# A change to a kernel

A Trainium2 kernel in raw Bass. Each change is traced through the code before it is run; then its result is given, and at the end why.

## The inputs

From the reference program:

~~~python
D_MODEL = 1024
BATCH = 1
SEQ = 256
DEPTH = 2
DEC_BATCH = 8
DEC_SEQ = 1
PAST_LEN = 2048
PAGE_SIZE = 128
MIX_WIDTH = D_MODEL
BRANCH = MIX_WIDTH // 4
S5_CH = 16
S5_GROUPS = BRANCH // S5_CH
S5_STATE = 64
HG_HEADS = 4
HG_DK = BRANCH // HG_HEADS
HG_DV = BRANCH // HG_HEADS
GLA_HEADS = 4
GLA_DK = BRANCH // (2 * GLA_HEADS)
GLA_DV = BRANCH // GLA_HEADS
GLA_LOWRANK = 16
GLA_TAU = 16.0
RET_HEADS = 4
RET_DK = BRANCH // (2 * RET_HEADS)
RET_DV = BRANCH // RET_HEADS
GATED_CHUNK = 16
RET_CHUNK = 64
ROPE_BASE = 10000.0
EPS = 1e-6
SPLIT_WIDTHS = (BRANCH, BRANCH,
                BRANCH, BRANCH, BRANCH, BRANCH,
                GLA_HEADS * GLA_DK, GLA_HEADS * GLA_DK, BRANCH, GLA_LOWRANK, BRANCH,
                RET_HEADS * RET_DK, RET_HEADS * RET_DK, BRANCH, BRANCH)
N_IN = sum(SPLIT_WIDTHS)
kernel_name = 'hybrid_s5_hgrn2_gla_retnet_step'
~~~

The reference program's inputs, by name, type and shape:

~~~text
x_prompt: float32 [1, 256, 1024]
x_sample: float32 [8, 1, 1024]
state_s5_re: float32 [2, 8, 16, 64]
state_s5_im: float32 [2, 8, 16, 64]
state_hgrn: float32 [2, 8, 4, 64, 64]
state_gla: float32 [2, 8, 4, 32, 64]
state_ret: float32 [2, 8, 4, 32, 64]
norm_w: float32 [2, 1024]
final_norm_w: float32 [1024]
w_in: float32 [2, 1024, 3088]
w_out: float32 [2, 1024, 1024]
s5_lam_re: float32 [2, 16, 64]
s5_lam_im: float32 [2, 16, 64]
s5_log_step: float32 [2, 16]
s5_b_re: float32 [2, 16, 64, 16]
s5_b_im: float32 [2, 16, 64, 16]
s5_c_re: float32 [2, 16, 16, 64]
s5_c_im: float32 [2, 16, 16, 64]
s5_d: float32 [2, 256]
s5_w_glu: float32 [2, 256, 256]
hgrn_lb_logits: float32 [2, 256]
hgrn_norm_w: float32 [2, 256]
gla_w_gate_up: float32 [2, 16, 128]
gla_b_gate: float32 [2, 128]
gla_norm_w: float32 [2, 256]
ret_norm_w: float32 [2, 256]
~~~

## The kernel

This version passes the check below. Parts that the changes do not touch are left out, as marked.

~~~python
from contextlib import ExitStack
from math import factorial
import numpy as np
import concourse.bass as bass
from concourse import mybir
F32 = mybir.dt.float32
I32 = mybir.dt.int32
ALU = mybir.AluOpType
ACT = mybir.ActivationFunctionType
P = 128
DEPTH = 2
D = 1024
KT = D // P
TP = 256
NS = 8
TT = TP + NS
NCH = 25
NZ = 8
NP = NCH - NZ
BL = 32
NB = TP // BL
NL = 5
SL = 4
SC = TP // SL
S5T = 8
NPW = SL + 1
KH = KT // 2
RING = 12
EPS = 1e-6
LN2_HI, LN2_LO = 0.693359375, -2.12194440e-4
# ... lines 31 to 39 stand in the diff
     DEPTH * S5T]).tolist()
_CW = [("m64", 2), ("m32", 4), ("m2", 2), ("gamma", 1), ("mult", NPW + SC),
       ("ident", P), ("rot", P),
       ("cos", TT), ("sin", TT), ("kdec", TP), ("decay", 4 * TP),
       ("pair", P), ("sel_a", P), ("sel_b", P), ("mean64", P), ("rev", P), ("eye64", 64)]
CST_PARTS = ("m64", "ident", "cos", "decay")
CW = {}
_at = 0
for _n, _w in _CW:
    CW[_n] = (_at, _at + _w)
    _at += _w
CN = _at
CST_AT = [CW[_n][0] for _n in CST_PARTS] + [CN]
def constants():
# ... lines 54 to 62 left out
    half = 16
    rot = np.zeros((P, P))
    for i in p:
        if i % 32 < half:
            rot[i + half, i] = -1.0
        else:
            rot[i - half, i] = 1.0
# ... lines 70 to 77 left out
    t["mult"] = np.tile(np.concatenate([np.arange(NPW), np.arange(SC)])[None, :], (P, 1))
    pos = np.arange(TT)
    pos = np.where(pos < TP, pos, 2048).astype(np.float32)
    inv = (np.float32(10000.0) ** (-np.arange(half, dtype=np.float32) / np.float32(half))).astype(np.float32)
    ang = (pos[None, :] * inv[p % 32 % half][:, None]).astype(np.float32).astype(np.float64)
# ... lines 83 to 95 left out
def build(nc, xt, w_in, w_out, par_d, s5m, w_glu, w_up, s5_in, hg_in, gla_in, ret_in, cst, msk,
          y_out, s5p_out, hgp_out, glap_out, retp_out, s5s_out, hgs_out, glas_out, rets_out):
    with ExitStack() as ctx:
        def sb(name, *shape, dt=F32):
            return ctx.enter_context(nc.sbuf_tensor(name, [P, *shape], dt))
        def sem(name):
            return ctx.enter_context(nc.semaphore(name))
        x = sb("x", KT, TT)
        wring = sb("wring", RING, KH, P)
# ... lines 105 to 121 left out
        lr_t, rstd = u[:, 0, :], u[:, 1, :]
# ... lines 123 to 143 left out
        ss = sb("ss", 4, NS, 64)
        f4 = sb("f4", 4, NS)
        k4 = sb("k4", 4, NS)
        qs_hg = sb("qs_hg", 2, NS, 2)
        qs_gr = sb("qs_gr", 2, NS, 4)
# ... lines 149 to 154 left out
        sincos = sb("sincos", 2, LS, NPW)
# ... lines 156 to 179 left out
        sv = [lev[:, 512 * i:512 * i + 512] for i in range(4)]
        NY = S5T * (NS + SC)
        yb, yt2 = lev[:, 3072:3072 + NY], lev[:, 3072 + NY:3072 + 2 * NY]
        yg = u
        wg = s5m_t[:, 0:2, :, :].rearrange("p a s c -> p (a s c)").rearrange("p (k m c) -> p k m c", k=2, m=2)
        wup = sb("wup", DEPTH, P)
        glu = rqm
        pr = [ctx.enter_context(nc.psum_tensor(f"pr{i}", [P, 512], F32)) for i in range(3)]
        wk = ctx.enter_context(nc.psum_tensor("wk", [P, 5, 512], F32))
        def c(name):
            return cs[:, CW[name][0]:CW[name][1]]
        x_in = [sem(f"x_in{i}") for i in range(2)]
# ... lines 192 to 198 stand in the diff
        s5s_used, s5f_ready, r2_used = (sem(n) for n in ("s5s_used", "s5f_ready", "r2_used"))
        ss_in = sem("ss_in")
        out_sem = sem("out_sem")
        sum_ready, diag_used = sem("sum_ready"), sem("diag_used")
        half_done = sem("half_done")
        ms_done, proj_done, lrup_done, s5v_done, diag_done, lvl_done, tr_done, kv_done = (
            sem(n) for n in ("ms_done", "proj_done", "lrup_done", "s5v_done", "diag_done", "lvl_done", "tr_done", "kv_done"))
        rot_done, rsc_done, y_done, vb_done, o_done, rst_done, so_done, glu_done = (
            sem(n) for n in ("rot_done", "rsc_done", "y_done", "vb_done", "o_done", "rst_done", "so_done", "glu_done"))
        mean_done, var_done, out_done, gtr_done, kt_done = (
            sem(n) for n in ("mean_done", "var_done", "out_done", "gtr_done", "kt_done"))
        act_step, sq_ready, rstd_ready, chunk_evac, l_ready, k3_ready, eb_ready, qh_ready, tr_evac = (
            sem(n) for n in ("act_step", "sq_ready", "rstd_ready", "chunk_evac", "l_ready", "k3_ready", "eb_ready", "qh_ready", "tr_evac"))
        gtr_evac, sin_ready, y_evac, tanh_ready, glu_tanh, osq_ready, ors_ready, lb_act, lb2_act = (
            sem(n) for n in ("gtr_evac", "sin_ready", "y_evac", "tanh_ready", "glu_tanh", "osq_ready", "ors_ready", "lb_act", "lb2_act"))
        dve_step, h_ready, t_ready, ls_ready, tree_ready, op_ready, lvl_used = (
            sem(n) for n in ("dve_step", "h_ready", "t_ready", "ls_ready", "tree_ready", "op_ready", "lvl_used"))
        lb_ready, ph_ready, tab_ready, tmat_ready, u_ready, s5v_used, s_ready, qk_ready = (
            sem(n) for n in ("lb_ready", "ph_ready", "tab_ready", "tmat_ready", "u_ready", "s5v_used", "s_ready", "qk_ready"))
        s3_ready, rqm_ready, attr_ready, kvb_ready, ss_ready, tin_ready, yg_ready, vb_used, ym_ready = (
            sem(n) for n in ("s3_ready", "rqm_ready", "attr_ready", "kvb_ready", "ss_ready", "tin_ready", "yg_ready", "vb_used", "ym_ready"))
        o_ready, mean_used, mix_ready, out_used, fin_ready, st_ready, lm_ready, zero_ready = (
            sem(n) for n in ("o_ready", "mean_used", "mix_ready", "out_used", "fin_ready", "st_ready", "lm_ready", "zero_ready"))
        pool_step, bb_ready, ca_ready, fs_ready, vd_ready, q4_ready, s5s_part, set_ready = (
            sem(n) for n in ("pool_step", "bb_ready", "ca_ready", "fs_ready", "vd_ready", "q4_ready", "s5s_part", "set_ready"))
        def chain(eng, steps):
            last = [None, {}]
            def step(ins, signal=None):
                s = signal if signal is not None else steps
                n = last[1].get(s.name, 0) + 1
                last[1][s.name] = n
                ins.then_inc(s, 1)
                last[0] = (s, n)
            def settle():
                eng.wait_ge(*last[0])
# ... lines 234 to 244 left out
        def ring_free(eng, layer, i):
            i -= 3
            if i < 0:
                layer, i = layer - 1, i + USES
            if layer < 0:
                return
            if i < NCH:
                eng.wait_ge(chunk_evac, layer * NCH + i + 1)
            elif i < NCH + 2:
                eng.wait_ge(mean_used, layer * 2 + i - NCH + 1)
            elif i < NCH + 8:
                t = i - NCH - 2
                eng.wait_ge(ors_ready, layer * 8 + t + (1 if t < 4 else 2))
            else:
                eng.wait_ge(out_used, layer * KT + i - NCH - 8 + 1)
        def half_used(eng, j):
# ... lines 261 to 263 left out
            if j % 2 == 0:
                eng.wait_ge(half_done, j // 2 + 1)
            elif i < NCH:
                eng.wait_ge(proj_done, before * NCH + i + 1)
# ... lines 268 to 271 left out
        def ring_bank(layer, i):
            return pr[(layer * USES + i) % 3]
        block = ctx.enter_context(nc.Block())
        @block.sync
        def _(sp):
            def const(i):
                part = slice(CST_AT[i], CST_AT[i + 1])
                sp.dma_start(cs[:, part], cst[:, part]).then_inc(cst_in[i], 16)
            for i in range(2):
                half = slice(KT // 2 * i, KT // 2 * (i + 1))
                sp.dma_start(x[:, half, :], xt[:, half, :]).then_inc(x_in[i], 16)
            use = 0
            def chunk(src):
                nonlocal use
                for half in (slice(0, KH), slice(KH, KT)):
                    half_used(sp, use - RING)
                    sp.dma_start(wring[:, use % RING, :, :], src[:, half]).then_inc(w_in_sem[use % RING], 16)
                    use += 1
            for layer in range(DEPTH):
# ... lines 291 to 297 stand in the diff
                    if layer == 0 and i == 5:
                        sp.dma_start(s5i[:, :, :, :, :], s5_in).then_inc(small_in, 16)
                        sp.dma_start(masks[:, :, :], msk).then_inc(small_in, 16)
                    if layer == 0 and i in (7, 9):
                        const(2 if i == 7 else 3)
                    if i == 11:
                        if layer:
                            sp.wait_ge(state_out, 16 * 8 * layer)
                            sp.wait_ge(so_done, layer)
                        sp.dma_start(ss[:, 0:2, :, :], hg_in[layer]).then_inc(ss_in, 16)
                        sp.dma_start(ss[:, 2, :, :], gla_in[layer]).then_inc(ss_in, 16)
                        sp.dma_start(ss[:, 3, :, :], ret_in[layer]).then_inc(ss_in, 16)
                    if i == NCH - 3:
                        sp.wait_ge(bb_ready, layer + 1)
                        sp.wait_ge(ca_ready, layer + 1)
                        sp.dma_start(wg, w_glu[layer]).then_inc(wg_in, 16)
                for i in range(KT):
                    chunk(w_out[layer, i])
                    if i == 3 and layer + 1 < DEPTH:
                        sp.wait_ge(glu_done, layer + 1)
                        sp.dma_start(s5m_t[:, :, :, :], s5m[layer + 1]).then_inc(s5m_in, 16)
                    if i == 4:
                        sp.wait_ge(s5f_ready, layer + 1)
                        sp.wait_ge(s3_ready, layer + 1)
                        sp.wait_ge(ss_ready, layer + 1)
                        sp.wait_ge(st_ready, layer + 1)
                    if i >= 4:
                        states = ((s5p_out[layer], s5f[:, :, :]), (s5s_out[layer], s5n[:, :, :, :]),
                                  (hgp_out[layer], s3[:, 0:2, NB, :]), (glap_out[layer], s3[:, 2, NB, :]),
                                  (retp_out[layer], retf[:, :]), (hgs_out[layer], ss[:, 0:2, :, :]),
                                  (glas_out[layer], ss[:, 2, :, :]), (rets_out[layer], ss[:, 3, :, :]))
                        for dst, src in states[2 * (i - 4):2 * (i - 4) + 2]:
                            sp.dma_start(dst, src).then_inc(state_out, 16)
            sp.wait_ge(state_out, 16 * 8 * DEPTH)
            for k in range(0, KT, 2):
                sp.wait_ge(fin_ready, k + 2)
                sp.dma_start(y_out[:, k:k + 2, :], h[:, k:k + 2, :]).then_inc(out_sem, 16)
            sp.wait_ge(out_sem, 16 * KT // 2)
        @block.tensor
        def _(pe):
            use = [0]
            def product(layer, i, done, operand):
                ring_free(pe, layer, i)
                act_in = h if done is proj_done else zs
                for half in range(2):
                    slot = use[0] % RING
                    pe.wait_ge(w_in_sem[slot], 16 * (use[0] // RING + 1))
                    use[0] += 1
                    for n in range(KH):
                        k = KH * half + n
                        if operand is not None:
                            part_ready(pe, operand, k)
                        mm = nc.tensor.matmul(ring_bank(layer, i)[:, 0:TT], wring[:, slot, n, :], act_in[:, k, :],
                                              start=(k == 0), stop=(k == KT - 1))
                    mm.then_inc(done if half else half_done, 1)
            def mean_square(n):
                if n:
                    pe.wait_ge(sum_ready, n)
                    nc.tensor.matmul(wk[:, 0, 0:TT], ones_d[:, :], h[:, 0, :], start=True, stop=False)
                    pe.wait_ge(sq_ready, n * KT + KT)
                    nc.tensor.matmul(wk[:, 0, 0:TT], ones_d[:, :], h[:, KT - 1, :], start=False, stop=True).then_inc(ms_done, 1)
                    return
                for k in range(KT):
                    pe.wait_ge(sq_ready, k + 1)
                    mm = nc.tensor.matmul(wk[:, 0, 0:TT], ones_d[:, :], h[:, k, :], start=(k == 0), stop=(k == KT - 1))
# ... lines 363 to 373 stand in the diff
                pe.wait_ge(attr_ready, layer + 1)
                for r in range(4):
                    for n in range(4):
                        src = (bb_re, bb_im)[r // 2][:, 4 * (r % 2) + n, :, :]
                        mm = nc.tensor.transpose(wk[:, r, P * n:P * n + P], src.rearrange("p j c -> p (j c)"), c("ident"))
                    mm.then_inc(gtr_done, 1)
            def s5_response(layer):
                pe.wait_ge(ca_ready, layer + 1)
                pe.wait_ge(tr_evac, layer * 6 + 6)
                for pair in range(S5T // 2):
                    for n, s in ((n, pair + 4 * half) for n in range(2) for half in range(2)):
                        b, ca = ((bb_re, ca_re), (bb_im, ca_im))[n]
                        mm = nc.tensor.matmul(wk[32 * (s // 4):32 * (s // 4) + 32, 4, P * (s % 4):P * (s % 4) + P], b[:, s, 0, :],
                                              ca[:, s, 0:SL, :].rearrange("p j c -> p (j c)"),
                                              start=(n == 0), stop=(n == 1))
                mm.then_inc(kt_done, 1)
            def s5_inputs(layer):
                pe.wait_ge(u_ready, layer + 1)
                pe.wait_ge(gtr_evac, layer * 4 + 4)
                for n in range(2):
                    for s in range(S5T):
                        a = (NS + SC) * (s % 4)
                        mm = nc.tensor.matmul(wk[:, 2 * n + s // 4, a:a + NS + SC], gtr[:, n, s, :], ub[:, s, 0:NS + SC],
                                              start=True, stop=True)
                mm.then_inc(s5v_done, 1)
            def s5_outputs(layer, n):
# ... lines 400 to 405 left out
                for s in range(4 * n, 4 * n + 4):
# ... lines 407 to 410 left out
                    mm = nc.tensor.matmul(dst, ca_im[:, s, 1:NPW, :].rearrange("p j c -> p (j c)"), si[:, s, :],
                                          start=False, stop=True)
                mm.then_inc(y_done, 1)
            def diagonal(layer):
# ... lines 415 to 420 left out
                for t in range(2):
                    mm = nc.tensor.matmul(wk[:, t, TP:2 * TP], c("pair")[64 * t:64 * t + 64, :], qk[64 * t:64 * t + 64, 2, 0:TP], start=True, stop=True)
                mm.then_inc(diag_done, 1)
            def level(layer, n):
                pe.wait_ge(op_ready, layer * (NL + 1) + n + 1)
                if n == 0:
                    pe.wait_ge(chunk_evac, layer * NCH + C_GK + 1)
# ... lines 428 to 430 left out
                groups = [slice(64 * r, 64 * r + 64) for r in range(2)]
                for blk in range(2):
                    S, T = slice(P * blk, P * blk + P), slice((64 >> n) * blk, (64 >> n) * blk + (64 >> n))
                    for t in range(2):
                        a = P * t + 64 * blk
                        for r, rows in enumerate(groups):
                            nc.tensor.matmul(wk[:, 2 * (n % 2) + r, a:a + 64], k3[rows, t, S], right[rows, t, T, :],
                                             start=True, stop=True)
                    for r, rows in enumerate(groups):
                        out = wk[:, 2 * (n % 2) + r, TP:2 * TP].rearrange("p (g b t) -> p g b t", g=2, b=2)[:, :, blk, :]
                        mm = nc.tensor.matmul(out, k3[rows, 2, S], right[rows, 2:4, T, :], start=True, stop=True)
                mm.then_inc(lvl_done, 1)
            def turn(layer, r, tiles):
# ... lines 444 to 448 left out
                for n, t in enumerate(tiles):
                    mm = nc.tensor.transpose(wk[:, 4, P * n:P * n + P], t, c("ident"))
                mm.then_inc(tr_done, 1)
            def block_states(layer):
# ... lines 453 to 456 left out
                for blk in range(2):
                    for t in range(2):
                        for j in range(4):
                            rows = slice(32 * j, 32 * j + 32)
                            for hh in range(2):
                                cols = slice(64 * hh, 64 * hh + 64)
                                nc.tensor.matmul(wk[cols, j, (3 * blk + t) * 64:(3 * blk + t) * 64 + 64],
                                                 ket[rows, blk, t, cols], vt[rows, blk, t, cols], start=True, stop=True)
                    for j in range(4):
                        rows = slice(32 * j, 32 * j + 32)
                        for hd in range(4):
                            mm = nc.tensor.matmul(wk[32 * hd:32 * hd + 32, j, (3 * blk + 2) * 64:(3 * blk + 2) * 64 + 64],
                                                  ket[rows, blk, 2, 32 * hd:32 * hd + 32],
                                                  vt[rows, blk, 2 + hd // 2, 64 * (hd % 2):64 * (hd % 2) + 64],
                                                  start=True, stop=True)
                mm.then_inc(kv_done, 1)
            def rotate(layer):
                pe.wait_ge(chunk_evac, layer * NCH + C_RK + 1)
                pe.wait_ge(lvl_used, layer * NL + NL)
                for n in range(2):
                    mm = nc.tensor.matmul(wk[:, 2 + n, 0:TT], c("rot"), r2[:, n, :], start=True, stop=True)
                mm.then_inc(rot_done, 1)
            def ret_scores(layer):
                pe.wait_ge(rqm_ready, layer + 1)
                pe.wait_ge(s3_ready, layer + 1)
                for hd in (0, 2, 1, 3):
                    rows = slice(64 * (hd // 2), 64 * (hd // 2) + 64)
                    nc.tensor.matmul(wk[:, hd, 0:TP], r2[rows, 1, 0:P], rqm[rows, hd % 2, 0:TP], start=True, stop=True)
                for hd in (0, 2, 1, 3):
                    rows = slice(64 * (hd // 2), 64 * (hd // 2) + 64)
                    mm = nc.tensor.matmul(wk[:, hd, TP:384], r2[rows, 1, P:TP], rqm[rows, hd % 2, P:TP], start=True, stop=True)
                mm.then_inc(rsc_done, 1)
            def sample_v(layer, n):
                pe.wait_ge(vd_ready, layer * 3 + n + 1)
                if n == 0:
                    pe.wait_ge(s5v_used, layer + 1)
                    for t in range(2):
                        mm = nc.tensor.matmul(wk[:, t, :], c("mean64"), vd[:, t, :], start=True, stop=True)
                else:
                    for t in range(2):
                        mm = nc.tensor.matmul(wk[:, 1 + n, :], c(("sel_a", "sel_b")[t]), vd[:, t, :],
                                              start=(t == 0), stop=(t == 1))
                mm.then_inc(vb_done, 1)
            def gated_outputs(layer, kind):
# ... lines 501 to 504 left out
                heads = [slice(0, 64), slice(64, 128)]
                for t in range(2):
                    vtile = 2 * kind + t
                    for blk in range(2):
                        for hh, rows in enumerate(heads):
                            nc.tensor.matmul(wk[rows, kind, TP * t + P * blk:TP * t + P * blk + P],
                                             vt[:, blk, vtile, rows],
                                             att[:, hh if kind == 0 else t, t if kind == 0 else 2 + hh, blk, :],
                                             start=(t == 0 and blk == 0), stop=False, skip_group_check=True)
                    for b in range(1, NB):
                        for hh, rows in enumerate(heads):
                            st = s3[:, t if kind == 0 else 2, b, :]
                            q = qh[:, 4 * kind + 2 * t + hh, BL * b:BL * b + BL]
                            mm = nc.tensor.matmul(wk[rows, kind, TP * t + BL * b:TP * t + BL * b + BL], st, q,
                                                  start=False, stop=(t == 1 and b == NB - 1), skip_group_check=True)
                mm.then_inc(o_done, 1)
            def ret_outputs(layer):
                heads = [slice(0, 64), slice(64, 128)]
                for t in range(2):
                    for hh, rows in enumerate(heads):
                        nc.tensor.matmul(wk[rows, 2, TP * t:TP * t + TP], vt[:, 0, 4 + t, rows], attr[:, 2 * t + hh, 0:TP],
                                         start=(t == 0), stop=False, skip_group_check=True)
                    for hh, rows in enumerate(heads):
                        mm = nc.tensor.matmul(wk[rows, 2, TP * t + P:TP * t + TP], vt[:, 1, 4 + t, rows],
                                              attr[:, 2 * t + hh, TP:384], start=False, stop=(t == 1), skip_group_check=True)
                mm.then_inc(o_done, 1)
                for blk in range(2):
                    mm = nc.tensor.matmul(wk[:, 3, 0:TP], krt[:, blk, :],
                                          vt[:, blk, 4:6, :].rearrange("p a c -> p (a c)"), start=(blk == 0), stop=(blk == 1))
                mm.then_inc(rst_done, 1)
            def sample_outputs(layer, part):
                pe.wait_ge(ss_ready, layer + 1)
# ... lines 537 to 551 stand in the diff
                pe.wait_ge(yg_ready, layer + 1)
                pe.wait_ge(wg_in, 16 * (layer + 1))
                pe.wait_ge(o_ready, layer * 4 + 2)
                for m in range(2):
                    for k in range(2):
                        mm = nc.tensor.matmul(wk[:, m, 0:TT], wg[:, k, m, :], yg[:, k, :],
                                              start=(k == 0), stop=(k == 1))
                mm.then_inc(glu_done, 1)
            def ret_means(layer):
                pe.wait_ge(o_ready, layer * 4 + 4)
                for t in range(2):
                    i = NCH + t
                    ring_free(pe, layer, i)
                    nc.tensor.matmul(ring_bank(layer, i)[:, 0:TT], c("mean64"), o[:, 4 + t, :], start=True, stop=True)\
                        .then_inc(mean_done, 1)
            def head_norms(layer):
                for t in range(6):
                    i = NCH + 2 + t
                    ring_free(pe, layer, i)
                    pe.wait_ge(osq_ready, layer * 2 + (1 if t < 4 else 2))
                    nc.tensor.matmul(ring_bank(layer, i)[:, 0:TT], c("mean64"), osq[:, t, :], start=True, stop=True)\
                        .then_inc(var_done, 1)
            def project_out(layer, m):
                product(layer, NCH + 8 + m, out_done, 2 * layer + 1 if m == 0 else None)
            pe.wait_ge(zero_ready, 1)
# ... lines 577 to 584 stand in the diff
                    if i == C_GV1:
                        if layer == 0:
                            pe.wait_ge(cst_in[1], 16)
                        pe.wait_ge(chunk_evac, layer * NCH + C_I1 + 1)
                        turn(layer, 0, [v[:, t, P * b:P * b + P] for b in range(2) for t in range(2)])
                    if i == C_RQ:
                        pe.wait_ge(chunk_evac, layer * NCH + C_GV1 + 1)
                        turn(layer, 1, [v[:, 2 + t, P * b:P * b + P] for b in range(2) for t in range(2)])
                    if i == C_RK:
                        pe.wait_ge(op_ready, (layer + 1) * (NL + 1))
                        turn(layer, 2, [k3[:, t, 0:P] for t in range(3)])
                        turn(layer, 3, [k3[:, t, P:TP] for t in range(3)])
# ... lines 597 to 626 left out
                project(layer, NCH - 1)
# ... lines 628 to 635 left out
        def _(act):
# ... lines 637 to 642 left out
            def rsqrt_of(src, dst, signal):
                step(fn(dst, src, ACT.Ln, bias=EPS))
# ... lines 645 to 657 left out
            def evac(layer, i, dst, scale=1.0):
                act.wait_ge(proj_done, layer * NCH + i + 1)
                m = dst.shape[0]
                step(fn(dst, ring_bank(layer, i)[0:m, 0:TT], ACT.Copy, scale=scale), chunk_evac)
# ... lines 662 to 717 left out
            def silu(layer, i):
                act.wait_ge(proj_done, layer * NCH + i + 1)
                step(fn(zs[:, i - NP, :], ring_bank(layer, i)[:, 0:TT], ACT.Silu), chunk_evac)
            def s5_evac(layer, n):
                act.wait_ge(y_done, layer * 2 + n + 1)
                step(fn(yb[:, NY // 2 * n:NY // 2 * n + NY // 2], wk[:, 4, 0:NY // 2], ACT.Copy), y_evac)
            act.dma_start(parm[:, :], par_d).then_inc(par_in, 16)
            act.dma_start(cs[:, 0:CST_AT[1]], cst[:, 0:CST_AT[1]]).then_inc(cst_in[0], 16)
            use_logs()
            for layer in range(DEPTH):
                norm(layer)
                if layer == 0:
# ... lines 730 to 737 stand in the diff
                keys(layer)
                evac(layer, C_Q1, q3[:, 1, :])
                evac(layer, C_GQ, q3[:, 2, :], 32 ** -0.5)
                decays(layer)
                evac(layer, C_GK, k3[:, 2, :])
                evac(layer, C_I0, v[:, 0, :])
                evac(layer, C_I1, v[:, 1, :])
                evac(layer, C_GV0, v[:, 2, :])
                evac(layer, C_GV1, v[:, 3, :])
                turned(layer, 0, vt[:, :, 0:2, :])
                evac(layer, C_RQ, r2[:, 0, :])
                turned(layer, 1, vt[:, :, 2:4, :])
                evac(layer, C_RK, r2[:, 1, :])
# ... lines 751 to 753 left out
                evac(layer, C_RV0, v[:, 4, :])
                evac(layer, C_RV1, v[:, 5, :])
                evac(layer, C_U0, u[:, 0, :])
                use_silu()
                turned(layer, 4, vt[:, :, 4:6, :])
                evac(layer, C_U1, u[:, 1, :])
                turned(layer, 5, krt[:, :, :])
                for i in range(NP, NCH):
# ... lines 762 to 767 left out
                    if i == NP + 1:
                        act.wait_ge(angles_ready, layer + 1)
# ... lines 770 to 774 left out
                for tiles in (range(0, 4), range(4, 6)):
                    for t in tiles:
                        act.wait_ge(var_done, layer * 6 + t + 1)
                        step(fn(rs[:, t, :], ring_bank(layer, NCH + 2 + t)[:, 0:TT], ACT.Ln, bias=EPS), ors_ready)
                    settle()
                    part = rs[:, tiles.start:tiles.stop, :]
                    step(fn(part, part, ACT.Exp, scale=-0.5), ors_ready)
            norm(DEPTH)
        @block.vector
        def _(dve):
            step, settle = chain(dve, dve_step)
            tt, ts, stt, cp = (nc.vector.tensor_tensor, nc.vector.tensor_scalar,
# ... lines 787 to 804 left out
            def accurate_exp(dst, src, tmp):
                r, k, q = tmp
                step(ts(r, src, -87.0, 88.0, ALU.max, ALU.min))
# ... lines 808 to 812 left out
                for part in (LN2_HI, LN2_LO):
                    step(stt(out=r, in0=k, scalar=-part, in1=r, op0=ALU.mult, op1=ALU.add))
# ... lines 815 to 825 left out
            def s5_phases():
                lr, li = par(Q_LR, LS), par(Q_LI, LS)
                accurate_exp(sw[:, 0, :], par(Q_LS, LS), [sw[:, n, :] for n in (1, 2, 3)])
                step(tt(sw[:, 1, :], lr, sw[:, 0, :], ALU.mult))
                step(tt(sw[:, 2, :], li, sw[:, 0, :], ALU.mult))
                settle()
                step(tt(mag[:, :, :], sw[:, 1, :].unsqueeze(2).to_broadcast([P, LS, NPW]),
                        c("mult")[:, 0:NPW].unsqueeze(1).to_broadcast([P, LS, NPW]), ALU.mult))
                settle()
                flat = mag[:, :, :].rearrange("p s m -> p (s m)")
                accurate_exp(flat, flat, [z[:, :, :].rearrange("p s m -> p (s m)") for z in (are, aim, mtmp)])
                step(ts(sw[:, 2, :], sw[:, 2, :], 1.0 / (2 * np.pi), None, ALU.mult))
                settle()
                step(ts(sw[:, 3, :], sw[:, 2, :], MAGIC, MAGIC, ALU.add, ALU.subtract))
                settle()
                step(tt(sw[:, 2, :], sw[:, 2, :], sw[:, 3, :], ALU.subtract))
                settle()
                step(ts(sw[:, 3, :], sw[:, 2, :], float(SL), None, ALU.mult))
                settle()
                step(ts(sw[:, 4, :], sw[:, 3, :], MAGIC, MAGIC, ALU.add, ALU.subtract))
                settle()
                step(tt(turn4[:, :], sw[:, 3, :], sw[:, 4, :], ALU.subtract))
                settle()
                s5_turns(sw[:, 2, :], c("mult")[:, 0:NPW], sinp, cosp, None)
            def accurate_sines():
                x1 = sincos[:, :, :, :].rearrange("p a s m -> p (a s m)")
                x2, q = (z[:, 0:x1.free_size()] for z in (turns, turnr))
                step(ts(x1, x1, 2 * np.pi, None, ALU.mult))
                settle()
                step(tt(x2, x1, x1, ALU.mult))
                settle()
                series = [(-1.0) ** (k // 2) / factorial(k) for k in range(19, 1, -2)]
                step(ts(q, x2, series[0], None, ALU.mult))
                for term in series[1:]:
                    settle()
                    step(stt(out=q, in0=q, scalar=term, in1=x2, op0=ALU.add, op1=ALU.mult))
                settle()
                step(stt(out=x1, in0=q, scalar=1.0, in1=x1, op0=ALU.add, op1=ALU.mult))
                settle()
            def s5_turns(turn, mult, dst_sin, dst_cos, signal):
                n, m = turn.free_size(), mult.free_size()
                t, r = (z[:, 0:n * m].rearrange("p (s m) -> p s m", s=n) for z in (turns, turnr))
# ... lines 868 to 877 left out
            def s5_chunk_angles(layer):
                if layer:
                    settle()
                s5_turns(turn4[:, S5T * layer:S5T * layer + S5T], c("mult")[:, NPW:], sinc, cosc, angles_ready)
# ... lines 882 to 912 left out
            def s5_c(layer, part):
                L = slice(S5T * layer, S5T * layer + S5T)
# ... lines 915 to 921 left out
                if part == 0:
# ... lines 923 to 932 left out
            def s5_b(layer, part):
                L = slice(S5T * layer, S5T * layer + S5T)
# ... lines 935 to 938 left out
                dst, first, second, op = ((bb_re, b_r, b_i, ALU.subtract), (bb_im, b_i, b_r, ALU.add))[part]
# ... lines 940 to 942 left out
                step(tt(dst, dst, bb_t, op), bb_ready if part else None)
            def s5_within(layer):
# ... lines 945 to 947 left out
                step(cp(m4[:, :, :], mag[:, S5T * layer:S5T * layer + S5T, SL:SL + 1].to_broadcast([P, S5T, SC])))
# ... lines 949 to 951 left out
                for q in range(4):
                    for half in range(2):
                        src = wk[32 * half:32 * half + 32, 4, :].rearrange("p (s m) -> p s m", s=4)[:, :, 0:32 * (q + 1)]
                        step(cp(qrt(tmat, q)[:, 4 * half:4 * half + 4, 32 * (3 - q):P], src))
# ... lines 956 to 959 left out
            def s5_relay(layer):
# ... lines 961 to 963 left out
                for a in range(4):
                    src = qrt(u, a)[:, :, 0:TP].rearrange("p t (k j) -> p t k j", j=SL)
                    for q in range(4):
                        dst = qrt(ub, q)[:, :, NS:NS + SC].rearrange("p (t s) k -> p t s k", t=2)[:, :, a, :]
                        step(cp(dst, src[:, :, :, 3 - q]))
                    for n, dst in enumerate((qrt(ub, 3)[:, :, NS + SC:], qrt(ub, 0)[:, :, 0:NS])):
                        step(cp(dst.rearrange("p (t s) k -> p t s k", t=2)[:, :, a, :], qrt(u, a)[:, :, TP:TT]),
# ... lines 971 to 1011 left out
            def gate(layer):
# ... lines 1013 to 1025 left out
                src = x3[:, :, 0:TP]
                for n in range(1, NL + 1):
                    pair = src.rearrange("p g (n w) -> p g n w", w=2)
                    src = block_decays(n)
                    step(tt(src, pair[:, :, :, 0], pair[:, :, :, 1], ALU.add), tree_ready if n == NL else None)
                    settle()
            def level_operands(layer, n):
                if n == 0:
                    dve.wait_ge(eb_ready, layer * 2 + 1)
                    dve.wait_ge(chunk_evac, layer * NCH + C_GQ + 1)
# ... lines 1036 to 1048 left out
                for g in range(2):
                    part = slice(2 * g, 2 * g + 2)
                    left = dec[:, 2:3, :, 0:1] if g else dec[:, 0:2, :, 0:1]
                    step(tt(q[:, part, :, 1, :], q[:, part, :, 1, :], left.to_broadcast([P, 2, TP // (2 * h), h]), ALU.mult),
                         op_ready if g else None)
            def level_scores(layer, n):
# ... lines 1055 to 1059 left out
                for g in range(2):
                    part = slice((TP >> n) * g, (TP >> n) * g + (TP >> n))
                    step(nc.vector.copy_predicated(out[:, :, part], mk, data[:, :, part]), lvl_used if g else None)
# ... lines 1063 to 1068 left out
            def carry(layer):
# ... lines 1070 to 1074 left out
                for b in range(NB):
# ... lines 1076 to 1081 left out
                    else:
                        step(cp(s3[:, :, 1, :], kv))
# ... lines 1084 to 1101 left out
            def sample_states(layer):
# ... lines 1103 to 1116 left out
                fl = ss[:, :, :, :].rearrange("p a b c -> p (a b c)")
                step(tt(fl, fl, kvb, ALU.add), ss_ready)
            def gather_outputs(layer):
                dve.wait_ge(vd_ready, layer * 3 + 3)
                for kind in range(3):
                    dve.wait_ge(o_done, layer * 3 + kind + 1)
                    dst, src = o[:, 2 * kind:2 * kind + 2, 0:TP], wk[:, kind, :].rearrange("p (t n) -> p t n", t=2)
                    step(tt(dst, src, dst, ALU.add) if kind < 2 else cp(dst, src), o_ready)
                dve.wait_ge(rst_done, layer + 1)
                if layer:
                    dve.wait_ge(state_out, 16 * 8 * layer)
                for hd in range(4):
                    step(cp(qrt(retf, hd), qrt(wk, hd)[:, 3, 64 * hd:64 * hd + 64]), st_ready if hd == 3 else None)
# ... lines 1130 to 1138 stand in the diff
                step(tt(yt2, yb, yb, ALU.mult))
                settle()
                step(ts(yt2, yt2, GELU_A, 1.0, ALU.mult, ALU.add))
                settle()
                step(tt(yt2, yt2, yb, ALU.mult), tin_ready)
            def s5_back(layer):
                dve.wait_ge(tanh_ready, layer + 1)
                step(stt(out=yb, in0=yt2, scalar=1.0, in1=yb, op0=ALU.add, op1=ALU.mult))
                settle()
                yv = yb.rearrange("p (t s k) -> p t s k", t=2, s=4)
                for a in range(4):
                    for j in range(4):
# ... lines 1151 to 1160 left out
            def center(layer):
                for t in range(2):
                    dve.wait_ge(mean_done, layer * 2 + t + 1)
                    step(tt(o[:, 4 + t, :], o[:, 4 + t, :], ring_bank(layer, NCH + t)[:, 0:TT], ALU.subtract), mean_used)
            def square_outputs(layer, part):
                settle()
                step(tt(osq[:, part, :], o[:, part, :], o[:, part, :], ALU.mult), osq_ready)
# ... lines 1168 to 1177 left out
                        settle()
                    step(tt(zs[:, 2 + t, :], zs[:, 2 + t, :], rs[:, t, :], ALU.mult), mix_ready)
            def residual(layer, m):
                dve.wait_ge(out_done, layer * KT + m + 1)
                step(tt(x[:, m, :], x[:, m, :], ring_bank(layer, NCH + 8 + m)[:, 0:TT], ALU.add), out_used)
            def sum_squares(layer, m):
                dve.wait_ge(sq_ready, (layer + 1) * KT + m + 1)
                settle()
                step(tt(h[:, 0, :], h[:, 0, :], h[:, m, :], ALU.add), sum_ready if m == KT - 2 else None)
            step(nc.vector.memset(ones_d[:, :], 1.0 / D), zero_ready)
            step(nc.vector.memset(sr[:, :, 0:1], 0.0))
            step(nc.vector.memset(si[:, :, 0:1], 0.0))
# ... lines 1190 to 1200 stand in the diff
                s5_c(layer, 0)
                if layer:
                    s5_c(layer, 1)
                gate(layer)
                dve.wait_ge(k3_ready, layer + 1)
                level_operands(layer, 0)
                dve.wait_ge(chunk_evac, layer * NCH + C_GK + 1)
                step(stt(out=qk[:, 0:2, 0:TP], in0=q3[:, 0:2, 0:TP], scalar=64.0, in1=k3[:, 0:2, 0:TP], op0=ALU.mult, op1=ALU.mult))
                step(tt(qk[:, 2, 0:TP], q3[:, 2, 0:TP], k3[:, 2, 0:TP], ALU.mult), qk_ready)
                if layer == 0:
                    dve.wait_ge(small_in, 32)
                for n in range(NL):
# ... lines 1213 to 1230 left out
                square_outputs(layer, slice(0, 4))
                head_gates(layer, range(0, 4))
                center(layer)
                square_outputs(layer, slice(4, 6))
# ... lines 1235 to 1245 left out
        def _(pool):
            step, settle = chain(pool, pool_step)
            tt, cp = nc.gpsimd.tensor_tensor, nc.gpsimd.tensor_copy
            def s5_samples(layer):
                L = slice(S5T * layer, S5T * layer + S5T)
# ... lines 1251 to 1262 left out
                step(cp(sr[:, :, SC:], s_r))
                step(cp(si[:, :, SC:], s_i))
# ... lines 1265 to 1267 left out
            def sample_v(layer, n):
                pool.wait_ge(chunk_evac, layer * NCH + (C_I1, C_GV1, C_RV1)[n] + 1)
# ... lines 1270 to 1279 left out
            def sample_gates(layer):
                pool.wait_ge(eb_ready, layer * 2 + 1)
                pool.wait_ge(rqm_ready, layer + 1)
                pool.wait_ge(ss_in, 48 * (layer + 1))
                step(cp(f4[:, 0:3, :], eb[:, :, TP:TT]))
                step(cp(f4[:, 3, :], c("gamma").to_broadcast([P, NS])))
                step(cp(k4[:, 0:3, :], k3[:, :, TP:TT]))
                step(nc.gpsimd.tensor_scalar(k4[:, 3, :], r2[:, 1, TP:TT], 32 ** -0.5, None, ALU.mult))
                for t in range(2):
                    step(tt(qs_hg[:, t, :, :], q3[:, t, TP:TT].unsqueeze(2).to_broadcast([P, NS, 2]),
                            c("m64").unsqueeze(1).to_broadcast([P, NS, 2]), ALU.mult))
                step(tt(qs_gr[:, 0, :, :], q3[:, 2, TP:TT].unsqueeze(2).to_broadcast([P, NS, 4]),
                        c("m32").unsqueeze(1).to_broadcast([P, NS, 4]), ALU.mult))
                step(tt(qs_gr[:, 1, :, :], r2[:, 0, TP:TT].unsqueeze(2).to_broadcast([P, NS, 4]),
                        c("m32").unsqueeze(1).to_broadcast([P, NS, 4]), ALU.mult), q4_ready)
                settle()
# ... lines 1296 to 1301 stand in the diff
            for layer in range(DEPTH):
                if layer == 0:
                    for n in range(2):
                        pool.wait_ge(cst_in[n], 16)
                    pool.wait_ge(tab_ready, 1)
                s5_samples(layer)
                sample_gates(layer)
                for n in range(4):
                    decay_sample_state(layer, n)
                for n in range(3):
                    sample_v(layer, n)
_OUTS = [("y", (P, KT, TT)), ("s5p", (DEPTH, P, 2, S5T)), ("hgp", (DEPTH, P, 2, 64)), ("glap", (DEPTH, P, 64)),
         ("retp", (DEPTH, P, 64)), ("s5s", (DEPTH, P, 2, S5T, NS)), ("hgs", (DEPTH, P, 2, NS, 64)),
         ("glas", (DEPTH, P, NS, 64)), ("rets", (DEPTH, P, NS, 64))]
def layouts(d):
# ... lines 1317 to 1323 left out
    for i, col in enumerate(CHUNKS):
        n = 16 if i == C_LR else P
# ... lines 1326 to 1335 left out
    step = np.repeat(f["s5_log_step"][:, :, None], 64, 2)
# ... lines 1337 to 1347 left out
    out["w_up"] = f["gla_w_gate_up"].transpose(1, 0, 2)
# ... lines 1349 to 1377 left out
~~~

## The check

Each version is built for the chip and then run in the instruction-level simulator with its race detector on. The run must end, and the outputs must be finite and agree with the reference within bounds. A version can fail by a data race, a semaphore race, a deadlock, NaN or inf, wrong values, a read of memory that it has not written, or a refusal by the build. The simulator fills memory that was never written with NaN and refuses most reads of bytes that still belong to an earlier tile.

## Change 1, to the kernel above

~~~diff
--- before.py
+++ after.py
@@ -31,9 +31,9 @@
 MAGIC = 12582912.0
 TWO_PI = 6.283185
 GELU_A, GELU_C = 0.044715, 0.7978845608028654
-(C_LR, C_F0, C_F1, C_Q0, C_Q1, C_GQ, C_GK, C_I0, C_I1, C_GV0, C_GV1,
+(C_F0, C_LR, C_F1, C_Q0, C_Q1, C_GQ, C_GK, C_I0, C_I1, C_GV0, C_GV1,
  C_RQ, C_RK, C_RV0, C_RV1, C_U0, C_U1) = range(NP)
-CHUNKS = [2048, 768, 896, 512, 640, 1536, 1664, 1024, 1152, 1792, 1920, 2320, 2448, 2576, 2704, 0, 128,
+CHUNKS = [768, 2048, 896, 512, 640, 1536, 1664, 1024, 1152, 1792, 1920, 2320, 2448, 2576, 2704, 0, 128,
           256, 384, 1280, 1408, 2064, 2192, 2832, 2960]
 (Q_NORM, Q_FINAL, Q_LOGIT, Q_GLAB, Q_HEADG, Q_S5D, Q_LR, Q_LI, Q_LS, Q_END) = np.cumsum(
     [0, DEPTH * KT, KT, DEPTH * 2, DEPTH, DEPTH * 6, DEPTH * S5T, DEPTH * S5T, DEPTH * S5T,
@@ -192,7 +192,7 @@
         par_in, small_in = sem("par_in"), sem("small_in")
         cst_in = [sem(f"cst_in{i}") for i in range(4)]
         w_in_sem = [sem(f"w_slot{i}") for i in range(RING)]
-        wup_in, angles_ready = sem("wup_in"), sem("angles_ready")
+        wup_in, wup_zero, angles_ready = sem("wup_in"), sem("wup_zero"), sem("angles_ready")
         wg_in = sem("wg_in")
         s5m_in = sem("s5m_in")
         state_out = sem("state_out")
@@ -291,7 +291,9 @@
                 for i in range(NCH):
                     chunk(w_in[layer, i])
                     if layer == 0 and i == 1:
-                        sp.dma_start(wup[0:16, :, :], w_up).then_inc(wup_in, 16)
+                        sp.wait_ge(wup_zero, 1)
+                        for q in range(4):
+                            sp.dma_start(wup[32 * q:32 * q + 16, :, :], w_up).then_inc(wup_in, 16)
                         sp.dma_start(s5m_t[:, :, :, :], s5m[0]).then_inc(s5m_in, 16)
                     if layer == 0 and i == 3:
                         const(1)
@@ -363,11 +365,21 @@
                 mm.then_inc(ms_done, 1)
             def project(layer, i):
                 product(layer, i, proj_done, 2 * layer if i == 0 else None)
+            def project_low_rank(layer):
+                ring_free(pe, layer, C_LR)
+                for half in range(2):
+                    slot = use[0] % RING
+                    pe.wait_ge(w_in_sem[slot], 16 * (use[0] // RING + 1))
+                    use[0] += 1
+                    for n in range(KH):
+                        mm = nc.tensor.matmul(ring_bank(layer, C_LR)[32 * n:32 * n + 32, 0:TT], wring[:, slot, n, 0:32],
+                                              h[:, KH * half + n, :], start=(half == 0), stop=(half == 1))
+                    mm.then_inc(proj_done if half else half_done, 1)
             def low_rank(layer):
                 pe.wait_ge(chunk_evac, layer * NCH + C_LR + 1)
                 if layer == 0:
-                    pe.wait_ge(wup_in, 16)
-                nc.tensor.matmul(wk[:, 1, 0:TT], wup[0:16, layer, :], lr_t[0:16, :], start=True, stop=True)\
+                    pe.wait_ge(wup_in, 16 * 4)
+                nc.tensor.matmul(wk[:, 1, 0:TT], wup[:, layer, :], lr_t, start=True, stop=True)\
                     .then_inc(lrup_done, 1)
             def s5_turn(layer):
                 pe.wait_ge(bb_ready, layer + 1)
@@ -537,15 +549,16 @@
                 pe.wait_ge(q4_ready, layer + 1)
                 pe.wait_ge(y_evac, layer * 2 + 2)
                 if part == 0:
-                    for t in range(2):
-                        for b in range(NS):
-                            a = 2 * (NS * t + b)
-                            nc.tensor.matmul(wk[0:64, 4, a:a + 2], ss[:, t, b, :], qs_hg[:, t, b, :], start=True, stop=True)
+                    for b in range(NS):
+                        for t in range(2):
+                            a = 2 * b
+                            nc.tensor.matmul(wk[64 * t:64 * t + 64, 4, a:a + 2], ss[:, t, b, :], qs_hg[:, t, b, :],
+                                             start=True, stop=True)
                 else:
-                    for n in range(2):
-                        for b in range(NS):
-                            a = 32 + 4 * (NS * n + b)
-                            mm = nc.tensor.matmul(wk[0:64, 4, a:a + 4], ss[:, 2 + n, b, :], qs_gr[:, n, b, :],
+                    for b in range(NS):
+                        for n in range(2):
+                            a = 2 * NS + 4 * b
+                            mm = nc.tensor.matmul(wk[64 * n:64 * n + 64, 4, a:a + 4], ss[:, 2 + n, b, :], qs_gr[:, n, b, :],
                                                   start=True, stop=True)
                     mm.then_inc(so_done, 1)
             def glu_gate(layer):
@@ -577,8 +590,11 @@
             for layer in range(DEPTH):
                 mean_square(layer)
                 for i in range(NCH - 1):
-                    project(layer, i)
-                    if i == C_F0:
+                    if i == C_LR:
+                        project_low_rank(layer)
+                    else:
+                        project(layer, i)
+                    if i == C_F1:
                         low_rank(layer)
                     if C_I0 <= i < C_I0 + NL:
                         level(layer, i - C_I0)
@@ -730,8 +746,8 @@
                     act.wait_ge(par_in, 16)
                     act.wait_ge(cst_in[0], 16)
                     lower_bounds()
-                evac(layer, C_LR, lr_t[0:16, :])
                 evac(layer, C_F0, x3[:, 0, :])
+                evac(layer, C_LR, lr_t)
                 evac(layer, C_F1, x3[:, 1, :])
                 gate_logs(layer)
                 evac(layer, C_Q0, q3[:, 0, :])
@@ -1130,9 +1146,10 @@
                 dve.wait_ge(so_done, layer + 1)
                 for hh in range(2):
                     rows = slice(64 * hh, 64 * hh + 64)
-                    step(cp(o[rows, 0:2, TP:TT], wk[0:64, 4, 0:32].rearrange("p (t b h) -> p t b h", t=2, h=2)[:, :, :, hh]))
                     for n in range(2):
-                        src = wk[0:64, 4, 32 + 32 * n:64 + 32 * n].rearrange("p (b t h) -> p t b h", t=2, h=2)[:, :, :, hh]
+                        part = slice(64 * n, 64 * n + 64)
+                        step(cp(o[rows, n, TP:TT], wk[part, 4, 0:2 * NS].rearrange("p (b h) -> p b h", h=2)[:, :, hh]))
+                        src = wk[part, 4, 2 * NS:6 * NS].rearrange("p (b t h) -> p t b h", t=2, h=2)[:, :, :, hh]
                         step(cp(o[rows, 2 + 2 * n:4 + 2 * n, TP:TT], src), o_ready if hh and n else None)
             def s5_gelu(layer):
                 dve.wait_ge(y_evac, layer * 2 + 2)
@@ -1190,11 +1207,11 @@
             settle()
             dve.wait_ge(par_in, 16)
             dve.wait_ge(cst_in[0], 16)
-            s5_phases()
             for layer in range(DEPTH):
                 scale_x(layer, Q_NORM + layer * KT, h_ready)
                 if layer == 0:
                     lower_bounds()
+                    s5_phases()
                     accurate_sines()
                     s5_coefficients()
                     dve.wait_ge(set_ready, 1)
@@ -1296,6 +1313,7 @@
             def decay_sample_state(layer, n):
                 step(tt(ss[:, n, :, :], ss[:, n, :, :], f4[:, n, :].unsqueeze(2).to_broadcast([P, NS, 64]), ALU.mult),
                      fs_ready if n == 3 else None)
+            step(nc.gpsimd.memset(wup[:, :, :], 0.0), wup_zero)
             step(nc.gpsimd.memset(att[:, :, :, :, :], 0.0))
             step(nc.gpsimd.memset(ub[:, :, :], 0.0))
             step(nc.gpsimd.memset(tmat[:, :, :], 0.0), set_ready)
~~~

### Trace

1. The hunks, in order:
- Constants: `C_F0` becomes 0, `C_LR` 1, and `CHUNKS` swaps 768 and 2048.
- Semaphores: new `wup_zero`.
- SP: waits `wup_zero`, then four DMAs to `wup[32q:32q+16]`, with `wup_in` reaching 64.
- PE: new `project_low_rank` (ring bank, `wring`, `half_done`, `proj_done`). `low_rank` contracts 128 rows into `wk` bank 1.
- PE `sample_outputs`: bank 4, now partitions 0:128, columns 0:48.
- PE loop: dispatch on `C_LR`, with `low_rank` called after `C_F1`.
- ACT: evacuates F0, then `lr_t` whole (`u[:, 0, :]`), then F1.
- DVE: sample copies read bank 4 by halves.
- DVE: `s5_phases()` moves from before the layer loop to between `lower_bounds()` and `accurate_sines()`.
- Pool: `memset` of `wup`, signalling `wup_zero`.

2. Chunk order. SP loads `w_in[layer, i]`, and the layout tests `i == C_LR`, so chunk 0 has column 768 and chunk 1 has 2048. ACT evacuates in order 0, 1, 2, so `chunk_evac` reaches 1, 2, 3 for F0, LR, F1. PE runs `project(layer, 0)` with `operand = 2 * layer`, so the waits for the parts of `h` are still met on chunk 0. Chunk 1 follows on the same queue. Consistent.

3. `project_low_rank`, layer 0. Slots are use 2 and use 3; each wait is for 16. Half 0 writes quadrant n with `h[:, n]`, `start=True`. Half 1 writes it with `h[:, 4+n]`, `stop=True`. Do four open groups in one bank destroy each other? The Trainium skill's PSUM page makes the zero region the bank times the quadrants written, and each group owns one quadrant. The starts 0, 32, 64, 96 are legal column positions. The second half therefore adds to the first.

4. Counts of that function. Half 0 raises `half_done` once and half 1 raises `proj_done` once, as `product` does. `half_used` for an even use waits `j // 2 + 1`, so the ring recycling is unchanged. The increment sits on n=3, and matmuls complete in program order. `ring_free(pe, layer, 1)` looks three uses back: for layer 1 that is use 39 of layer 0, an `out_used` wait. Closed.

5. The low-rank sum. Quadrant q of `lr_t` holds the partial of k=q and k=4+q, and rows 32q..32q+15 of `wup` hold the same 16 rows of `w_up`. Contracting 128 rows gives the whole product. Rows 16 to 31 of each quadrant meet zeros from the memset, so finite values in the extra weight columns cancel. All 128 bank rows are written before ACT reads them, with `m = dst.shape[0]` = 128.

6. `wup` order. Could the memset fall on the loaded rows? Pool signals `wup_zero` on the memset and SP has `sp.wait_ge(wup_zero, 1)` before the four DMAs. The DMAs have disjoint destinations, and PE waits for 64, the full total. Pool has no wait ahead of the memset, so there is no cycle. Closed.

7. `low_rank` after `C_F1`. It waits `chunk_evac` 2 in layer 0. ACT reaches 2 after LR, needing only `proj_done` 2, which PE supplies earlier. ACT's F1 evacuation needs `proj_done` 3, supplied by `project(layer, 2)` before `low_rank`. `gate_logs` follows the F1 evacuation. No cycle. For layer 1, the wider write of `u[:, 0, :]` follows `proj_done`, and PE has finished `glu_gate`'s reads of `yg` by then.

8. Sample outputs. Part 0 at b=0, 4, 7 writes columns 0:2, 8:10, 14:16. Part 1 writes 16:20, 32:36, 44:48. DVE reads 0:16 as (b h), giving [64, 8] for `o[rows, n, TP:TT]`, and 16:48 as (b t h), giving [64, 2, 8]. Head 2t+hh goes where it went before. Each matmul is a single start/stop, so bit clearing harms nothing. The last matmul is b=7, n=1 and carries `so_done`. The `y_evac` wait precedes the newly used quadrants 2 and 3. Each copy has one PSUM input and an SBUF output. Closed.

9. The move of `s5_phases`. Its final statement is `s5_turns(sw[:, 2, :], c("mult")[:, 0:NPW], sinp, cosp, None)`, with no `settle()` behind it. The next code on DVE is now `accurate_sines`, whose first instruction is `step(ts(x1, x1, 2 * np.pi, None, ALU.mult))`, with `x1` the whole of `sincos`. No `settle()` stands before it. Does anything order the last write of `cosp` with this read?

10. Before the change, `scale_x` and `lower_bounds` lay between the two, and any wait there for a later DVE step also covered the earlier ones. Afterwards only the end of `s5_turns` can supply the wait. `sinp` and `cosp` are not defined in print, but their shape [LS, NPW] and the sine series over `sincos[:, 2, LS, NPW]` make them its two halves. The body of `s5_turns` is left out. Its `signal` argument is used with `angles_ready` by `s5_chunk_angles`, which ends at that call, so the signal belongs on the final write of the pair. The two printed callers add no `settle()` after it, and `s5_chunk_angles` has its own `settle()` at entry for layer 1, as if the function leaves steps unsettled.

11. Would queue order suffice? The Trainium skill's Vector engine page says the pipeline drain does not make a same-engine read after write safe: a semaphore is needed. `settle()` is that semaphore here, and the file places it between dependent steps throughout. Without one the read of `cosp` is unordered with its write, as is the overwrite in place. The same adjacency touches `turns` and `turnr`, through which `s5_turns` works and which `accurate_sines` reuses as `x2` and `q`; these writes come after a `settle()` and are covered.

12. Other effects of the move. `mult` lies in constant part 0, which is waited for. `turn4` is used only after `s5_phases`. `mag` and `sw` are written later than before, but their visible readers are on DVE afterwards. Whether the scratch aliases something that ACT or PE writes in layer 0 is in left-out lines.

13. Weighing. The projection, the `wup` copies and the sample outputs close on their waits and arithmetic. The move of `s5_phases` leaves `accurate_sines` directly behind an apparently unsettled write of `sincos`, in layer 0, early in the run. A trailing `settle()` inside the left-out body of `s5_turns` would save it, so this is likely rather than certain. The forecast is a data race on `sincos` between two DVE instructions.

Verdict before the run: it fails with a data race (chance of passing: 40 in 100).

### Result

The version failed with a data race.

~~~text
RaceCondition: Single-core race (core 0)
READ(sincos) without proper synchronization with prior op WRITE(sincos) which is DVE instruction #63, but this READ is only synchronized with DVE instructions through #62.
Prior Instruction I-2462 : DVE TensorTensor wait:S[dve_step]>=52 out=[dt.float32@sincos_set+80:[[160, 128], [1, 80]]] in=[dt.float32@lev_set+3072:[[4224, 128], [1, 80]], dt.float32@lev_set+3584:[[4224, 128], [1, 80]]] op=AluOpType.subtract  update:S[dve_step]++1
Current Instruction I-2463 : DVE TensorScalarPtr out=[dt.float32@sincos_set:[[160, 128], [1, 160]]] in=[dt.float32@sincos_set:[[160, 128], [1, 160]], 6.283185307179586] op0=AluOpType.mult reverse0=False op1=AluOpType.bypass reverse1=False apply_transpose=False is_tensor_scalar_addr=False is_scalar_tensor_tensor=False is_tensor_tensor_scan=False negate_second_output=False  update:S[dve_step]++1
~~~

## Trying a fix

Steps 9 to 11 found this fault. I-2462, DVE instruction #63, is the subtract that writes the second half of `sincos` (`+80`), the last write of `s5_turns`; I-2463 is the first multiply of `accurate_sines`, which reads all 160 columns with synchronization only through #62. A `settle()` between the two calls is missing.

~~~diff
--- before.py
+++ after.py
@@ -1213,4 +1213,5 @@
                     lower_bounds()
                     s5_phases()
+                    settle()
                     accurate_sines()
                     s5_coefficients()
~~~

`settle()` waits for the latest step on DVE, which is the subtract on the second half of `sincos`, so the in-place multiply is ordered after it. The wait adds no increment, so no count moves, and its increment comes from an earlier instruction of the same queue, so no cycle arises. The remaining risk is a second fault that the early race hid: in the projection, the sample outputs, or a left-out scratch alias of the moved phases. That risk is moderate. Chance of passing: 77 in 100.

The patched version passed the check.

The run confirms that the one added `settle()` removes the race and that no fault behind it fails this check; the patched version was not run on a chip. The patch cures the fault with only the order that the read needs and keeps the whole of change 1. The projection, the `wup` copies and the sample outputs passed together; none was tested alone.

## Why change 1 failed

An instruction on the Vector engine that reads what the one before it wrote needs a semaphore wait or an explicit drain between them. The rule comes from the message and from the Trainium skill's Vector engine page, where the DRAIN does not make a same-engine read after write safe. Before the change `scale_x` and `lower_bounds()` stood between the two; their bodies are left out, so a covering wait there is likely, not shown. The page measured stale tails on trn2, so a chip may read stale values here too; no chip run shows it for this pair.

The trace in hindsight. The forecast was right. Step 9 decided it by finding no `settle()` between the `s5_turns` call and the first instruction of `accurate_sines`; step 11 supplied the rule.

Step 10 inferred, since the lines are left out, that `sinp` and `cosp` are the halves of `sincos` and that `s5_turns` ends unsettled. The message agrees with the first and settles the second. The remark that a wait in `scale_x` or `lower_bounds` covered the old order still rests on unseen lines.

Step 12 left open what the scratch of `s5_phases` aliases. The message answers part of it: the two inputs of the subtract lie in `lev`, at `+3072` and `+3584`. It does not name every scratch tile or its other users; the patched version keeps the move and passed the check.

To carry over. When a block of Vector engine work is moved, check every write of the block that no wait covers yet against the reads of the code that now follows it, and look for a semaphore wait between them, since queue order does not supply one.
